# A change to a kernel

A Trainium2 kernel in Tile. Each change is traced through the code before it is run; then its result is given, and at the end why.

## The inputs

From the reference program:

~~~python
D_MODEL = 1024
BATCH = 1
SEQ = 512
DEPTH = 2
GROUP_W = D_MODEL // 2
HEAD_DIM = 64
N_HEADS = GROUP_W // HEAD_DIM
D_MIX = 3 * GROUP_W
NORM_EPS = 1e-6
DECAY_LORA = 64
ICL_LORA = 64
RWKV_IN = 3 * GROUP_W + DECAY_LORA + ICL_LORA
GN_EPS = 64e-5
CONV_W = 4
LRU_C = 8.0
Q_LORA = D_MODEL // 4
KV_LORA = D_MODEL // 8
QK_NOPE = 64
QK_ROPE = 32
V_DIM = HEAD_DIM
ROPE_BASE = 10000.0
Q_BLOCK = 128
SPLITS = (RWKV_IN, GROUP_W, GROUP_W, GROUP_W, Q_LORA, KV_LORA, QK_ROPE, GROUP_W)
D_IN = RWKV_IN + GROUP_W + GROUP_W + GROUP_W + Q_LORA + KV_LORA + QK_ROPE + GROUP_W
kernel_name = "hybrid_rwkv7_rglru_mla_heads"
~~~

The reference program's inputs, by name, type and shape:

~~~text
x: float32 [1, 512, 1024]
ln_g: float32 [2, 1024]
w_in: float32 [2, 1024, 4128]
rwkv_mu: float32 [2, 1664]
rwkv_w0: float32 [2, 512]
rwkv_w2: float32 [2, 64, 512]
rwkv_a0: float32 [2, 512]
rwkv_a2: float32 [2, 64, 512]
rwkv_k_k: float32 [2, 512]
rwkv_k_a: float32 [2, 512]
rwkv_r_k: float32 [2, 8, 64]
rwkv_lnx_g: float32 [2, 512]
rwkv_lnx_b: float32 [2, 512]
lru_conv_w: float32 [2, 4, 512]
lru_conv_b: float32 [2, 512]
lru_ga_w: float32 [2, 8, 64, 64]
lru_ga_b: float32 [2, 512]
lru_gx_w: float32 [2, 8, 64, 64]
lru_gx_b: float32 [2, 512]
lru_lam: float32 [2, 512]
lru_out_g: float32 [2, 512]
mla_q_norm_g: float32 [2, 256]
mla_w_uq: float32 [2, 256, 768]
mla_kv_norm_g: float32 [2, 128]
mla_w_ukv: float32 [2, 128, 1024]
mla_out_g: float32 [2, 512]
w_out: float32 [2, 1536, 1024]
final_g: float32 [1024]
~~~

## The kernel

This version passes the check below. Parts that the changes do not touch are left out, as marked.

~~~python
from contextlib import ExitStack
import concourse.bass as bass
import concourse.tile as tile
from concourse import mybir
from concourse._compat import with_exitstack
F32 = mybir.dt.float32
F32R = mybir.dt.float32r
BF16 = mybir.dt.bfloat16
I32 = mybir.dt.int32
AF = mybir.ActivationFunctionType
ALU = mybir.AluOpType
AX = mybir.AxisListType
PSUM = bass.MemoryType.PSUM
T = 512
D = 1024
DEPTH = 2
NH = 8
EPS = 1e-6
GN_EPS = 64e-5
LAT = 416
NEG = -1e30
EH = 0.6065306597126334
_VEC = [
    ("mu", 13), ("w0", 4), ("a0", 4), ("k_k", 4), ("k_a", 4), ("r_k", 4), ("lnx_g", 4), ("lnx_b", 4),
    ("cw", 16), ("cb", 4), ("ga_b", 4), ("gx_b", 4), ("lam", 4), ("out_g", 4), ("mla_g", 4), ("qn_g", 2), ("kvn_g", 1),
]
VO = {}
_o = 0
for _n, _c in _VEC:
    VO[_n] = _o
    _o += _c
NV = _o
_CST = [("ident", 128), ("bones", 128), ("amask", 128), ("cen", 128), ("kcos", 128), ("ksin", 128)]
CO = {}
_o = 0
for _n, _c in _CST:
    CO[_n] = (_o, _o + _c)
    _o += _c
NCST = _o
@with_exitstack
def body(ctx, tc, x, wc, wl, wo, w2a2, gagx, wuq, wukv, vec, ln_g, fin_g, cst, out, depth=DEPTH):
    nc = tc.nc
    V, A, G = nc.vector, nc.scalar, nc.gpsimd
    P1 = ctx.enter_context(tc.tile_pool(name="p1", bufs=1))
    SB = ctx.enter_context(tc.tile_pool(name="sb", bufs=1))
    PS = ctx.enter_context(tc.tile_pool(name="ps", bufs=1, space=PSUM))
    DR = ctx.enter_context(tc.tile_pool(name="dr", bufs=1, space=bass.MemoryType.DRAM))
    cnt = [0]
    WA, WB, WC, WD = 1000, 2, 3, 4
    def tl(tag, shape, dt=F32, bufs=1):
        cnt[0] += 1
        return SB.tile(list(shape), dt, tag=tag, name=f"{tag}_{cnt[0]}", bufs=bufs)
    def g2(shape=(128, 512)):
        return tl("g2", shape, F32, bufs=11)
    def c2(shape=(128, 512), dt=F32):
        return tl("c2", shape, dt, bufs=8)
    def c4(shape, dt=F32):
        return tl("c4", shape, dt, bufs=10)
    def c8(shape):
        return tl("c8", shape, F32, bufs=1)
    def am(shape):
        return tl("am", shape, F32, bufs=2)
    def sm(shape):
        return tl("sm", shape, F32, bufs=24)
    def ps(shape=(128, 512)):
        cnt[0] += 1
        return PS.tile(list(shape), F32, tag="ps", name=f"ps_{cnt[0]}", bufs=2)
    def ck(shape=(128, 512)):
        cnt[0] += 1
        return PS.tile(list(shape), F32, tag="ck", name=f"ck_{cnt[0]}", bufs=2)
    def acc(shape=(128, 512)):
        cnt[0] += 1
        return PS.tile(list(shape), F32, tag="acc", name=f"acc_{cnt[0]}", bufs=4)
    def spill():
        cnt[0] += 1
        return DR.tile([128, 512], F32, name=f"dr_{cnt[0]}")
    last = [None]
    cur = [None]
    SETS = {"S": "sigmoid_and_others", "E": "natural_log_exp_and_others", "Q": "sqrt_and_others"}
    NOSYNC = mybir.DependencyInfo(mybir.DependencyClass.NoSync, mybir.DependencyReason.DATA)
    def chained(ins):
        ins = getattr(ins, "ins", ins)
        if last[0] is not None:
            tc.add_manual_dep(ins, last[0].name, NOSYNC, reason="table order")
        last[0] = ins
    class Ordered:
        last = None
        on = False
        def keep(self):
            self.on, self.last = True, None
        def free(self):
            self.on = False
        def queue(self, ins):
            ins = getattr(ins, "ins", ins)
            if self.on:
                if self.last is not None:
                    tc.add_manual_dep(ins, self.last.name, NOSYNC, reason="issue order")
                self.last = ins
        def matmul(self, *a, **kw):
            self.queue(nc.tensor.matmul(*a, **kw))
        def transpose(self, *a, **kw):
            self.queue(nc.tensor.transpose(*a, **kw))
    PE = Ordered()
    def act(out, in_, func, **kw):
        st = {AF.Sigmoid: "S", AF.Tanh: "S", AF.Sqrt: "Q"}.get(func, "E")
        if cur[0] != st:
            chained(A.preload_act_table_set(SETS[st]))
            cur[0] = st
        chained(A.activation(out=out, in_=in_, func=func, **kw))
    def copy(out, in_, **kw):
        A.activation(out=out, in_=in_, func=AF.Copy, **kw)
    C = P1.tile([128, NCST], F32, name="C")
# ... lines 113 to 115 left out
    def norm_gains(g):
        gb = c4([128, D])
        nc.sync.dma_start(out=gb, in_=g.partition_broadcast(128))
        return gb
    def x_load(tt):
        h[tt] = c4([128, D])
        for n in range(2):
            (nc.sync, nc.scalar)[n].dma_start(out=h[tt][:, n * 512:(n + 1) * 512], in_=hsrc[tt, n])
    x_load(0)
    nc.sync.dma_start(out=C[:, 0:128], in_=cst[:, 0:128])
    grow = c4([1, D])
    nc.sync.dma_start(out=grow, in_=ln_g[0:1, :])
    vecs = P1.tile([128, DEPTH, NV], F32, name="vecs")
    nc.sync.dma_start(out=vecs, in_=vec)
    for tt in range(1, 4):
        x_load(tt)
    nc.sync.dma_start(out=C[:, 128:NCST], in_=cst[:, 128:NCST])
    def cc(n):
        return C[:, CO[n][0]:CO[n][1]]
    ident, bones, amask, cen = cc("ident"), cc("bones"), cc("amask"), cc("cen")
    kcos = cc("kcos").rearrange("p (n c) -> p n c", n=4)
    ksin = cc("ksin").rearrange("p (n c) -> p n c", n=4)
    identb = P1.tile([128, 128], BF16, name="identb")
    cmaskb = P1.tile([128, 128], BF16, name="cmaskb")
    cmk = g2([128, 128])
    nc.sync.dma_start(out=cmk, in_=cst[:, NCST + 1024:NCST + 1152])
    ones2 = P1.tile([128, 2], F32, name="ones2")
    G.memset(ones2, 1.0)
    smask = P1.tile([128, 8, 64], F32, name="smask")
    G.memset(smask, 1.0)
    G.memset(smask[:, :, 0:1], 0.0)
    omu = P1.tile([128, DEPTH, 13], F32, name="omu")
    def rsqrt(ms, shape, tag=None):
        y, t = [tl(tag, shape, bufs=2) if tag else sm(shape) for _ in range(2)]
        V.tensor_scalar(out=y.bitcast(I32), in0=ms.bitcast(I32), scalar1=1, scalar2=None, op0=ALU.logical_shift_right)
        V.tensor_scalar(out=y.bitcast(I32), in0=y.bitcast(I32), scalar1=-1.0, scalar2=float(0x5F3759DF), op0=ALU.mult, op1=ALU.add)
        for _ in range(3):
            V.tensor_tensor(out=t, in0=y, in1=y, op=ALU.mult)
            V.scalar_tensor_tensor(out=t, in0=t, scalar=-0.5, in1=ms, op0=ALU.mult, op1=ALU.mult)
            V.scalar_tensor_tensor(out=y, in0=t, scalar=1.5, in1=y, op0=ALU.add, op1=ALU.mult)
        return y
    def f(ap):
        return ap.bitcast(F32)
    def split(src, H, L, eng_l=None):
        copy(H, src)
        return (eng_l or V).tensor_tensor(out=L, in0=src, in1=f(H), op=ALU.subtract)
    wn = [0]
    wmod = [4]
    def weights(src, n=512):
        raw = tl("wr", [128, n], F32, bufs=3)
        nc.sync.dma_start(out=raw, in_=src)
        H = tl("wH", [128, n], F32R, bufs=4)
        L = tl("wL", [128, n], F32R, bufs=4)
        wn[0] += 1
        split(raw, H, L, V if wn[0] % wmod[0] == 0 else G)
        return H, L
    def mm3(o, a, b, start, stop):
        PE.matmul(o, a[0], b[0], start=start, stop=False)
        PE.matmul(o, a[0], b[1], start=False, stop=False)
        PE.matmul(o, a[1], b[0], start=False, stop=stop)
    def h_half(tt, n):
        if n == 0:
            hss[tt] = sm([128, 2])
        junk = g2()
        A.activation(out=junk, in_=h[tt][:, n * 512:(n + 1) * 512], func=AF.Square, scale=1.0 / 32.0, accum_out=hss[tt][:, n:n + 1])
    def h_rstd(tt):
        ms = sm([128, 1])
        V.scalar_tensor_tensor(out=ms, in0=hss[tt][:, 0:1], scalar=EPS, in1=hss[tt][:, 1:2], op0=ALU.add, op1=ALU.add)
        y, t = sm([128, 1]), sm([128, 1])
        act(y, ms, AF.Ln)
        act(y, y, AF.Exp, scale=-0.5)
        V.tensor_tensor(out=t, in0=y, in1=y, op=ALU.mult)
        V.scalar_tensor_tensor(out=t, in0=t, scalar=-0.5, in1=ms, op0=ALU.mult, op1=ALU.mult)
        V.scalar_tensor_tensor(out=y, in0=t, scalar=1.5, in1=y, op0=ALU.add, op1=ALU.mult)
        return y
    sp8 = P1.tile([128, DEPTH, 4], F32, name="sp8")
    nsp8 = P1.tile([128, DEPTH, 4], F32, name="nsp8")
# ... lines 193 to 195 left out
        V.scalar_tensor_tensor(out=l0, in0=lam, scalar=-1.0, in1=lam, op0=ALU.mult, op1=ALU.min)
        act(l1, l0, AF.Exp)
        V.tensor_scalar(out=l2, in0=l1, scalar1=2.0, scalar2=None, op0=ALU.add)
        V.reciprocal(out=l3, in_=l2)
        V.tensor_tensor(out=l1, in0=l1, in1=l3, op=ALU.mult)
        V.tensor_tensor(out=l2, in0=l1, in1=l1, op=ALU.mult)
        V.tensor_scalar(out=l3, in0=l2, scalar1=1.0 / 17.0, scalar2=1.0 / 15.0, op0=ALU.mult, op1=ALU.add)
# ... lines 203 to 205 left out
        V.tensor_tensor(out=l3, in0=l3, in1=l1, op=ALU.mult)
        V.tensor_scalar(out=l0, in0=lam, scalar1=-1.0, scalar2=0.0, op0=ALU.mult, op1=ALU.max)
        V.scalar_tensor_tensor(out=l0, in0=l3, scalar=2.0, in1=l0, op0=ALU.mult, op1=ALU.add)
        V.tensor_scalar(out=sp8, in0=l0, scalar1=8.0, scalar2=None, op0=ALU.mult)
        V.tensor_scalar(out=nsp8, in0=l0, scalar1=-8.0, scalar2=None, op0=ALU.mult)
    def norm_start(l, gb):
        xn[l] = (tl("xH", [128, 8, T], F32R), tl("xL", [128, 8, T], F32R), gb)
    def norm_gain(l, tt, n):
        hg[tt, n] = g2()
        (G, V)[n].tensor_tensor(out=hg[tt, n], in0=h[tt][:, n * 512:(n + 1) * 512], in1=xn[l][2][:, n * 512:(n + 1) * 512], op=ALU.mult)
    def norm_tile(l, tt):
        xH, xL, _ = xn[l]
        dg = tl("xt", [128, 128])
        V.tensor_scalar(out=dg, in0=ident, scalar1=h_rstd(tt), scalar2=None, op0=ALU.mult)
# ... lines 220 to 227 left out
    def final_tile(tt):
        rs = h_rstd(tt)
        for n in range(2):
            y = hg[tt, n]
            if n:
                V.tensor_scalar(out=y, in0=y, scalar1=rs, scalar2=None, op0=ALU.mult)
            else:
                copy(y, y, scale=rs)
            (nc.sync, nc.scalar)[n].dma_start(out=ov[:, tt, n * 512:(n + 1) * 512], in_=y)
    def one_layer(l):
        def vc(n, j):
            o = VO[n] + j
            return vecs[:, l, o:o + 1]
        xH, xL, _ = xn[l]
        def xk(k):
            return xH[:, k, :], xL[:, k, :]
        def proj(j, halves=False):
            if halves:
                o = acc()
                W = [weights(wc[l, j, :, 4 * hf:4 * hf + 4, :].rearrange("p k c -> p (k c)")) for hf in range(2)]
# ... lines 248 to 258 left out
        def proj_parts(j):
            o = acc()
            def part(hf):
                H, L = weights(wc[l, j, :, 4 * hf:4 * hf + 4, :].rearrange("p k c -> p (k c)"))
                for k in range(4):
                    s = slice(k * 128, (k + 1) * 128)
                    kk = 4 * hf + k
                    mm3(o, (H[:, s], L[:, s]), xk(kk), kk == 0, kk == 7)
            return o, [lambda: part(0), lambda: part(1)]
        def gate_raw(j, o=None):
            o = o or proj(j)
            z = g2()
            copy(z, o)
            return z
        def silu(z):
            s = g2()
            act(s, z, AF.Sigmoid)
            G.tensor_tensor(out=z, in0=z, in1=s, op=ALU.mult)
            return z
        def gate(j, o=None):
            return silu(gate_raw(j, o))
        def token_sums(sq):
            o = ck([128, 8])
            for tt in range(4):
                PE.matmul(o[:, 2 * tt:2 * tt + 2], sq[:, tt * 128:(tt + 1) * 128], ones2, start=True, stop=True)
            return o
        def mix_rstd(s):
            ms = sm([128, 8])
            V.tensor_scalar(out=ms, in0=s, scalar1=1.0 / 512.0, scalar2=EPS, op0=ALU.mult, op1=ALU.add)
            return rsqrt(ms, [128, 8])
        def ysplit(y, eng=None):
            t = c4([128, 2, T], F32R)
            split(y, t[:, 0, :], t[:, 1, :], eng or V)
            return t
        def out_proj(m, y, rs, final):
            if final:
                if l + 1 < depth:
                    norm_start(l + 1, norm_gains(ln_g[l + 1]))
                else:
                    xn[depth] = (None, None, norm_gains(fin_g))
            for n in range(2):
                hps, os = {}, {}
                def start(tt):
                    hps[tt] = tl("hp", [128, 512], bufs=3)
                    nc.sync.dma_start(out=hps[tt], in_=hsrc[tt, n])
                    os[tt] = acc()
                def mm(tt, k, W):
                    c = slice(tt * 128, (tt + 1) * 128)
                    mm3(os[tt], (y[k][:, 0, c], y[k][:, 1, c]), W, k == 0, k == 3)
                def finish(tt):
                    o, hp = os[tt], hps[tt]
                    if final and n == 0:
                        h[tt] = c4([128, D])
                    hv = h[tt][:, n * 512:(n + 1) * 512] if final else hp
                    if rs is None:
                        V.tensor_tensor(out=hv, in0=o, in1=hp, op=ALU.add)
                    else:
                        V.scalar_tensor_tensor(out=hv, in0=o, scalar=rs[:, 2 * tt:2 * tt + 1], in1=hp, op0=ALU.mult, op1=ALU.add)
                    if not final or l + 1 < depth:
                        hd = spill()
                        nc.sync.dma_start(out=hd, in_=hv)
                        hsrc[tt, n] = hd
                    if final:
                        h_half(tt, n)
                        norm_gain(l + 1, tt, n)
                        if n == 1:
                            norm_tile(l + 1, tt) if l + 1 < depth else final_tile(tt)
                if final and n == 1:
                    W = [weights(wo[l, m, n, :, k, :]) for k in range(4)]
                    for tt in range(4):
                        start(tt)
                        for k in range(4):
                            mm(tt, k, W[k])
                        finish(tt)
                else:
                    for tt in range(4):
                        start(tt)
                    for k in range(4):
                        W = weights(wo[l, m, n, :, k, :])
                        for tt in range(4):
                            mm(tt, k, W)
                    for tt in range(4):
                        finish(tt)
        wmod[0] = WD
        def mixed(j, halves=False):
            o = proj(j, halves)
            pd = tl("hp", [128, T + 1], bufs=3)
            G.memset(pd[:, 0:1], 0.0)
            copy(pd[:, 1:T + 1], o, scale=vc("mu", j))
            m = g2()
            V.scalar_tensor_tensor(out=m, in0=o, scalar=omu[:, l, j:j + 1], in1=pd[:, 0:T], op0=ALU.mult, op1=ALU.add)
            return m
        w2, wa = c4([128, 2, T], F32R), c4([128, 2, T], F32R)
        wf = g2()
        nc.sync.dma_start(out=wf, in_=w2a2[l])
        split(wf, w2[:, 0, :], w2[:, 1, :], G)
        m = mixed(12, True)
        act(m[0:64, :], m[0:64, :], AF.Tanh)
        split(m, wa[:, 0, :], wa[:, 1, :])
        AM = [am([128, 32, 128]) for _ in range(2)]
        UV = tl("UV", [128, 4, 8, 128])
        PC = tl("PC", [128, 4, 8], bufs=2)
        BT, AR, AT, bonus = [], [], [], []
        def ch8(ap):
            return ap.rearrange("p (c s) -> p c s", c=8)
        def ch42(ap, par):
            return ap.rearrange("p (c e s) -> p c e s", c=4, e=2)[:, :, par, :]
        for grp in range(2):
            sig = {}
            for p in (2 * grp, 2 * grp + 1):
                c = slice(p * 128, (p + 1) * 128)
                for n, rr in (("w0", slice(0, 64)), ("a0", slice(64, 128))):
                    o = ps()
                    mm3(o, (w2[rr, 0, c], w2[rr, 1, c]), (wa[rr, 0, :], wa[rr, 1, :]), True, True)
                    s = g2()
                    act(s, o, AF.Sigmoid, bias=vc(n, p))
                    sig[n, p] = s
            for p in (2 * grp, 2 * grp + 1):
                r, k, v = mixed(p, p == 0), mixed(4 + p), mixed(8 + p)
                cl, a = sig["w0", p], sig["a0", p]
                V.tensor_tensor_scan(out=cl, data0=smask.rearrange("p c s -> p (c s)"), data1=cl, initial=0.0, op0=ALU.mult, op1=ALU.add)
                pw = g2([128, 8, 65])
                G.memset(pw[:, :, 0:1], 1.0)
                act(pw[:, :, 1:65], ch8(cl), AF.Exp, scale=-EH)
                Q = cl
                act(Q, cl, AF.Exp, scale=EH)
                sq = c2()
                A.activation(out=sq, in_=k, func=AF.Square, scale=vc("k_k", p))
                o = ps()
                PE.matmul(o, bones, sq, start=True, stop=True)
                V.tensor_scalar(out=sq, in0=o, scalar1=1e-24, scalar2=None, op0=ALU.max)
                y, t = g2(), c2()
# ... lines 391 to 400 left out
                V.scalar_tensor_tensor(out=b, in0=kk, scalar=256.0, in1=a, op0=ALU.mult, op1=ALU.mult)
                V.tensor_scalar(out=a, in0=a, scalar1=1.0, scalar2=vc("k_a", p), op0=ALU.subtract, op1=ALU.mult)
                V.scalar_tensor_tensor(out=k, in0=a, scalar=1.0, in1=k, op0=ALU.add, op1=ALU.mult)
                G.tensor_tensor(out=ch8(ar[:, 1, :]), in0=ch8(r), in1=pw[:, :, 1:65], op=ALU.mult)
                copy(PC[:, p, :], pw[:, :, 64])
                bk = c4([128, 8, 2, 64])
                for par in range(2):
                    G.tensor_tensor(out=bk[:, par::2, par, :], in0=ch42(b, par), in1=ch42(Q, par), op=ALU.mult)
                    G.tensor_tensor(out=bk[:, par::2, 1 - par, :], in0=ch42(k, par), in1=ch42(Q, par), op=ALU.mult)
                bo = r
                V.scalar_tensor_tensor(out=bo, in0=r, scalar=vc("r_k", p), in1=k, op0=ALU.mult, op1=ALU.mult)
                o = ps()
                PE.matmul(o, bones, bo, start=True, stop=True)
                V.tensor_tensor(out=bo, in0=o, in1=v, op=ALU.mult)
                A.activation(out=bo, in_=bo, func=AF.Identity, bias=vc("lnx_b", p))
                bd = spill()
                nc.sync.dma_start(out=bd, in_=bo)
                bonus.append(bd)
                for par in range(2):
                    for e in range(2):
                        rr = slice(e * 64, (e + 1) * 64)
                        o = ps([128, 4, 128])
                        for cp in range(4):
                            ch = 2 * cp + par
                            PE.matmul(o[:, cp, :].rearrange("p (x s) -> p x s", x=2), bk[rr, ch, :, :].rearrange("p x s -> p (x s)"),
                                      ar[rr, :, ch * 64:(ch + 1) * 64], start=True, stop=True)
                        V.tensor_tensor(out=AM[par][:, p * 8 + e * 4:p * 8 + e * 4 + 4, :], in0=o,
                                        in1=amask.unsqueeze(1).to_broadcast([128, 4, 128]), op=ALU.mult)
                o = ps()
                for cp in range(4):
                    PE.transpose(o[:, cp * 128:(cp + 1) * 128], ar[:, 0, cp * 128:(cp + 1) * 128], ident)
                at = c2([128, 4, 128])
                copy(at.rearrange("p a b -> p (a b)"), o)
                AT.append(at)
                bt = c4([128, 8, 128])
                for j in range(2):
                    o = ps()
                    for i in range(4):
                        PE.transpose(o[:, i * 128:(i + 1) * 128], bk[:, 4 * j + i, :, :].rearrange("p x s -> p (x s)"), ident)
                    copy(bt[:, 4 * j:4 * j + 4, :].rearrange("p a b -> p (a b)"), o)
                BT.append(bt)
                o = ps([128, 4, 128])
                for cp in range(4):
                    PE.matmul(o[64:128, cp, :], v[:, (2 * cp) * 64:(2 * cp + 1) * 64], cen, start=True, stop=True)
                    PE.matmul(o[0:64, cp, :], v[:, (2 * cp + 1) * 64:(2 * cp + 2) * 64], cen, start=True, stop=True)
                copy(UV[64:128, p, 0::2, :], o[64:128])
                copy(UV[0:64, p, 1::2, :], o[0:64])
                AR.append(ar)
        if l == 0:
            decay_rates()
        wmod[0] = WA
        gza = []
        for p in range(4):
            z = gate(13 + p)
            zd = spill()
            nc.sync.dma_start(out=zd, in_=z)
            gza.append(zd)
        gz = [gate(21 + j) for j in range(2)]
        yb = []
        stb = {}
        gw = tl("w2", [128, 2, 4, 64])
        nc.sync.dma_start(out=gw, in_=gagx[l])
        st = {}
        def lru_a(*js, o=None):
            for j in js:
                o = o or proj(17 + j)
                ub = g2([128, T + 3])
                G.memset(ub[:, 0:3], 0.0)
                copy(ub[:, 3:], o)
                xc = g2()
                A.activation(out=xc, in_=o, func=AF.Identity, scale=vc("cw", 12 + j), bias=vc("cb", j))
                for t in range(3):
                    V.scalar_tensor_tensor(out=xc, in0=ub[:, t:t + T], scalar=vc("cw", 4 * t + j), in1=xc, op0=ALU.mult, op1=ALU.add)
                gt = []
                for w in range(2):
                    o = ps()
                    for e in range(2):
                        hr = slice(64 * e, 64 * e + 64)
                        PE.matmul(o[hr, :], gw[hr, w, j, :], xc[hr, :], start=True, stop=True)
                    s = g2()
                    act(s, o, AF.Sigmoid, bias=vc("gx_b" if w else "ga_b", j))
                    gt.append(s)
                G.tensor_tensor(out=gt[1], in0=gt[1], in1=xc, op=ALU.mult)
                th = g2()
                act(th, gt[0], AF.Tanh, scale=sp8[:, l, j:j + 1])
                st[j] = (gt[0], gt[1], th)
                o = None
        def lru_b(*js):
            for j in js:
                a, bx, th = st[j]
                act(a, a, AF.Exp, scale=nsp8[:, l, j:j + 1])
                a2 = g2()
                G.tensor_tensor(out=a2, in0=a, in1=a, op=ALU.mult)
                V.scalar_tensor_tensor(out=a2, in0=a2, scalar=1.0, in1=th, op0=ALU.add, op1=ALU.mult)
                V.tensor_scalar(out=a2, in0=a2, scalar1=1.0e-34, scalar2=None, op0=ALU.max)
                st[j] += (a2,)
            for j in js:
                a, bx, th, a2 = st[j]
                act(a2, a2, AF.Sqrt)
                G.tensor_tensor(out=bx, in0=bx, in1=a2, op=ALU.mult)
                hs = th
                V.tensor_tensor_scan(out=hs, data0=a, data1=bx, initial=0.0, op0=ALU.mult, op1=ALU.add)
                sq = a2
                if j == 0:
                    stb[0] = tl("sqn", [128, T])
                    A.activation(out=stb[0], in_=hs, func=AF.Square)
                else:
                    A.activation(out=sq, in_=hs, func=AF.Square)
                    G.tensor_tensor(out=stb[0], in0=stb[0], in1=sq, op=ALU.add)
                V.scalar_tensor_tensor(out=hs, in0=hs, scalar=vc("out_g", j), in1=gz[j], op0=ALU.mult, op1=ALU.mult)
                yb.append(hs)
        X = c4([128, 32, 32])
        for q in range(4):
            par, blk = q // 2, q % 2
            rows = slice(32 * q, 32 * q + 32)
            V.transpose(out=X[rows].rearrange("p t s -> p (t s)"), in_=AM[par][rows, :, blk * 32:(blk + 1) * 32].rearrange("p s t -> p t s"))
        tm = tl("xt", [128, 240])
        for k in range(1, 31):
            n = 31 - k
            tv = tm[:, 0:n * k].rearrange("p (t s) -> p t s", t=n)
            V.tensor_tensor(out=tv, in0=X[:, k + 1:32, k:k + 1].to_broadcast([128, n, k]),
                            in1=X[:, k:k + 1, 0:k].to_broadcast([128, n, k]), op=ALU.mult)
            V.tensor_tensor(out=X[:, k + 1:32, 0:k], in0=X[:, k + 1:32, 0:k], in1=tv, op=ALU.add)
        V.memset(X.rearrange("p t s -> p (t s)")[:, 0:1024:33], 1.0)
        X1 = c4([128, 32, 32])
        V.transpose(out=X1.rearrange("p s y -> p (s y)"), in_=X.rearrange("p t s -> p s t"))
        TT = c8([128, 64, 32])
        for q in range(4):
            par, blk = q // 2, q % 2
            rows = slice(32 * q, 32 * q + 32)
            if blk == 1:
                G.memset(TT[rows, 0:32, :], 0.0)
            V.transpose(out=TT[rows, blk * 32:(blk + 1) * 32, :].rearrange("p t s -> p (t s)"), in_=X[rows].rearrange("p t s -> p (t s)"))
        PE.keep()
        gz.append(gate(23))
        PX = {}
        def fill(n):
            if n % 2 == 0:
                PX[n // 2] = proj_parts((24, 17, 18, 19)[n // 2])
            PX[n // 2][1][n % 2]()
            if n == 1:
                gz.append(gate(24, PX[0][0]))
            elif n % 2 and n < 6:
                PE.free()
                lru_a(n // 2 - 1, o=PX[n // 2][0])
                PE.on = True
        for hf in range(2):
            go = ck([128, 16, 32])
            for i in range(16):
                for par in range(2):
                    r0 = slice(64 * par, 64 * par + 32)
                    r1 = slice(64 * par + 32, 64 * par + 64)
                    sy = 16 * hf + i
                    PE.matmul(go[r1, i, :], AM[par][r0, sy, 32:64], X1[r0, :, sy], start=True, stop=True)
            gs = c2([128, 16, 32])
            for par in range(2):
                r1 = slice(64 * par + 32, 64 * par + 64)
                copy(gs[r1], go[r1])
            fill(hf)
            xo = ck([128, 32, 16])
            for i in range(16):
                for par in range(2):
                    r0 = slice(64 * par, 64 * par + 32)
                    r1 = slice(64 * par + 32, 64 * par + 64)
                    PE.matmul(xo[r0, :, i], gs[r1, i, :], TT[r1, 32:64, 16 * hf + i], start=True, stop=True)
            for par in range(2):
                r0 = slice(64 * par, 64 * par + 32)
                copy(TT[r0, 32:64, 16 * hf:16 * hf + 16], xo[r0])
        wmod[0] = WB
        U0 = [c4([128, 2, 8, 64]) for _ in range(2)]
        for p in range(4):
            o = ck([128, 8, 64])
            for e in range(2):
                for cp in range(4):
                    for par in range(2):
                        kr_ = slice(64 * (1 - par), 64 * (1 - par) + 64)
                        ur = slice(64 * par, 64 * par + 64)
                        PE.matmul(o[ur, e * 4 + cp, :], AM[par][kr_, p * 8 + e * 4 + cp, 0:64], UV[kr_, p, 2 * cp + par, e * 64:(e + 1) * 64],
                                  start=True, stop=True)
            t = c2([128, 8, 64])
            copy(t, o)
            fill(2 + p)
            o = ck([128, 8, 64])
            for i in range(8):
                for par in range(2):
                    ur = slice(64 * par, 64 * par + 64)
                    PE.matmul(o[ur, i, :], TT[ur, :, p * 8 + i], t[ur, i, :], start=True, stop=True)
            copy(U0[p // 2][:, p % 2, :, :], o)
        WT = {}
        for hf in range(2):
            o = [ck([128, 2, 4, 64]) for _ in range(2)]
            for pp in range(2):
                for cp in range(4):
                    for par, e in ((0, 0), (1, 1), (0, 1), (1, 0)):
                        ur = slice(64 * par, 64 * par + 64)
                        hr = slice(64 * e, 64 * e + 64)
                        PE.matmul(o[par][hr, pp, cp, :], AT[2 * hf + pp][ur, cp, e * 64:(e + 1) * 64],
                                  TT[ur, :, (2 * hf + pp) * 8 + e * 4 + cp], start=True, stop=True)
            for par in range(2):
                WT[hf, par] = c2([128, 2, 4, 64])
                copy(WT[hf, par], o[par])
            fill(6 + hf)
        PE.free()
        lru_b(0, 1)
        S = c8([128, 8, 4, 64])
        G.memset(S[:, 0, :, :], 0.0)
        for ch in range(8):
            cp, par = ch // 2, ch % 2
            ur = slice(64 * par, 64 * par + 64)
            for e in range(2):
                hr = slice(64 * e, 64 * e + 64)
                uo = ck([128, 4, 64])
                for p in range(4):
                    PE.matmul(uo[ur, p, :], WT[p // 2, par][hr, p % 2, cp, :], S[hr, ch, p, :], start=True, stop=True)
                for hf in range(2):
                    V.tensor_tensor(out=UV[ur, 2 * hf:2 * hf + 2, ch, e * 64:(e + 1) * 64], in0=uo[ur, 2 * hf:2 * hf + 2, :],
                                    in1=U0[hf][ur, :, e * 4 + cp, :], op=ALU.add)
            if ch < 7:
                so = ck([128, 4, 64])
                for p in range(4):
                    for e in range(2):
                        hr = slice(64 * e, 64 * e + 64)
                        hc = slice(e * 64, (e + 1) * 64)
                        PE.matmul(so[hr, p, :], BT[p][:, ch, hc], UV[:, p, ch, hc], start=True, stop=True)
                sn = S[:, ch + 1, :, :]
                V.tensor_tensor(out=sn, in0=so, in1=S[:, ch, :, :], op=ALU.add)
                V.tensor_tensor(out=sn, in0=sn, in1=PC[:, :, ch:ch + 1].to_broadcast([128, 4, 64]), op=ALU.mult)
        yts = []
        vr = tl("vr", [128, 4, 4, 2])
        for cp in range(4):
            yt = c2([128, 4, 2, 64])
            sq = c2([128, 4, 2, 64])
            for e in range(2):
                yo = ck([128, 4, 64])
                hr = slice(64 * e, 64 * e + 64)
                hc = slice(e * 64, (e + 1) * 64)
                for p in range(4):
                    for par in range(2):
                        ch = 2 * cp + par
                        ur = slice(64 * par, 64 * par + 64)
                        PE.matmul(yo[ur, p, :], AR[p][hr, 1, ch * 64:(ch + 1) * 64], S[hr, ch, p, :], start=True, stop=False)
                    for par in range(2):
                        ch = 2 * cp + par
                        ur = slice(64 * par, 64 * par + 64)
                        PE.matmul(yo[ur, p, :], AM[par][:, p * 8 + e * 4 + cp, 64:128], UV[:, p, ch, hc], start=False, stop=True)
                V.tensor_copy(out=yt[:, :, e, :], in_=yo)
                A.activation(out=sq[:, :, e, :], in_=yo, func=AF.Square)
            V.tensor_reduce(out=vr[:, cp, :, :], in_=sq, axis=AX.X, op=ALU.add)
            yts.append(yt)
        V.tensor_scalar(out=vr, in0=vr, scalar1=1.0 / 64.0, scalar2=GN_EPS, op0=ALU.mult, op1=ALU.add)
        rs = rsqrt(vr, [128, 4, 4, 2], "vr2")
        for cp in range(4):
            V.tensor_tensor(out=yts[cp], in0=yts[cp], in1=rs[:, cp].unsqueeze(3).to_broadcast([128, 4, 2, 64]), op=ALU.mult)
        lru_a(2, o=PX[3][0])
        lru_a(3)
        lru_b(2, 3)
        rsb = mix_rstd(token_sums(stb[0]))
        yb = [ysplit(y) for y in yb]
        wmod[0] = WC
        lat = [acc([128, LAT]) for tt in range(4)]
        for kk in range(8):
            W = weights(wl[l, :, kk, :], LAT)
# ... lines 663 to 666 left out
        for tt in range(4):
            q = g2([128, 448])
            copy(q[:, 0:LAT], lat[tt])
            ln_t.append(q)
        lat = ln_t
        gzc = [gate(25 + p) for p in range(4)]
        lst = sm([128, 4, 2])
        for tt in range(4):
            j1 = g2([128, 256])
            A.activation(out=j1, in_=lat[tt][:, 0:256], func=AF.Square, scale=1.0 / 16.0, accum_out=lst[:, tt, 0:1])
            A.activation(out=j1[:, 0:128], in_=lat[tt][:, 256:384], func=AF.Square, scale=1.0 / 8.0, accum_out=lst[:, tt, 1:2])
        ms = sm([128, 4, 2])
        V.tensor_scalar(out=ms[:, :, 0:1], in0=lst[:, :, 0:1], scalar1=EPS, scalar2=None, op0=ALU.add)
        V.tensor_scalar(out=ms[:, :, 1:2], in0=lst[:, :, 1:2], scalar1=0.5, scalar2=EPS, op0=ALU.mult, op1=ALU.add)
        rl = rsqrt(ms, [128, 4, 2])
        for tt in range(4):
            q = ln_t[tt]
            V.tensor_scalar(out=q[:, 0:256], in0=lat[tt][:, 0:256], scalar1=rl[:, tt, 0:1], scalar2=None, op0=ALU.mult)
            V.tensor_scalar(out=q[:, 256:384], in0=lat[tt][:, 256:384], scalar1=rl[:, tt, 1:2], scalar2=None, op0=ALU.mult)
            a, b = tl("ro", [128, 32], bufs=4), tl("ro", [128, 32], bufs=4)
            V.tensor_tensor(out=a, in0=lat[tt][:, 384:416], in1=kcos[:, tt, :], op=ALU.mult)
            for d in range(2):
                V.tensor_tensor(out=b[:, 16 * d:16 * d + 16], in0=lat[tt][:, 400 - 16 * d:416 - 16 * d], in1=ksin[:, tt, 16 * d:16 * d + 16], op=ALU.mult)
            for d in range(2):
                V.tensor_tensor(out=q[:, 384 + 32 * d:416 + 32 * d], in0=a, in1=b, op=ALU.add)
        latT = []
        for s in range(3):
            p = ps()
            for tt in range(4):
                PE.transpose(p[:, tt * 128:(tt + 1) * 128], ln_t[tt][:, s * 128:(s + 1) * 128], ident)
            H, L = c2(dt=F32R), c2(dt=F32R)
            gv = vc("qn_g", s) if s < 2 else vc("kvn_g", 0)
            copy(H, p, scale=gv)
            V.scalar_tensor_tensor(out=L, in0=p, scalar=gv, in1=f(H), op0=ALU.mult, op1=ALU.subtract)
            latT.append((H, L))
        kr = ps()
        for tt in range(4):
            PE.transpose(kr[0:64, tt * 128:(tt + 1) * 128], ln_t[tt][:, 384:448], ident)
        ya = []
        for p in range(4):
            bo, zz = g2(), g2()
            nc.sync.dma_start(out=bo, in_=bonus[p])
            nc.sync.dma_start(out=zz, in_=gza[p])
            G.tensor_tensor(out=bo, in0=bo, in1=zz, op=ALU.mult)
            o = ps()
            for cp in range(4):
                PE.transpose(o[:, cp * 128:(cp + 1) * 128], yts[cp][:, p, :, :].rearrange("p a b -> p (a b)"), ident)
            V.scalar_tensor_tensor(out=zz, in0=o, scalar=vc("lnx_g", p), in1=zz, op0=ALU.mult, op1=ALU.mult)
            V.tensor_tensor(out=zz, in0=zz, in1=bo, op=ALU.add)
            ya.append(ysplit(zz))
        out_proj(1, yb, rsb, False)
        K2 = am([128, 4, 2, T])
        WK = weights(wukv[l, :, 0:512])
        for p in range(4):
            o = ps()
            s = slice(p * 128, (p + 1) * 128)
            mm3(o, (WK[0][:, s], WK[1][:, s]), latT[2], True, True)
            copy(K2[0:64, p, 0, :], o[0:64, :])
            copy(K2[64:128, p, 1, :], o[64:128, :])
            if p == 0:
                copy(K2[64:128, 0, 0, :], kr[0:64, :])
                copy(K2[0:64, 0, 1, :], kr[0:64, :])
            else:
                V.tensor_copy(out=K2[64:128, p, 0, :], in_=K2[64:128, 0, 0, :])
                V.tensor_copy(out=K2[0:64, p, 1, :], in_=K2[0:64, 0, 1, :])
        uvt = tl("UV", [128, 2, 2048])
        Vt = uvt[:, 0, :].rearrange("p (t h i) -> p t h i", t=4, h=8)
        PT = uvt[:, 1, :].rearrange("p (k t) -> p k t", k=4)
        WV = weights(wukv[l, :, 512:1024])
        for tt in range(4):
            c = slice(tt * 128, (tt + 1) * 128)
            o = ps()
            mm3(o, (latT[2][0][:, c], latT[2][1][:, c]), WV, True, True)
            copy(Vt[:, tt, :, :].rearrange("p h i -> p (h i)"), o)
        qtab = c4([128, 2, T])
        nc.sync.dma_start(out=qtab, in_=cst[:, NCST:NCST + 1024].rearrange("p (e t) -> p e t", e=2))
        qT = am([128, 8, T])
        for hh in range(2):
            WQ = [weights(wuq[l, hh, :, k, :]) for k in range(2)]
# ... lines 746 to 803 left out
    for tt in range(4):
# ... lines 805 to 808 left out
        if tt == 3:
            with tc.issue_after(getattr(last_v, "ins", last_v)):
                V.tensor_scalar(out=omu, in0=vecs[:, :, 0:13], scalar1=-1.0, scalar2=1.0, op0=ALU.mult, op1=ALU.add)
                V.tensor_copy(out=cmaskb, in_=cmk)
                V.tensor_copy(out=identb, in_=ident)
    for l in range(depth):
        one_layer(l)
def _constants():
    import numpy as np
    f32 = np.float32
    p = np.arange(128)
    ident = np.eye(128, dtype=f32)
    bones = (p[:, None] // 64 == p[None, :] // 64).astype(f32)
    s = p[:, None] % 64
    t = p[None, :] % 64
    amask = np.where(p[None, :] < 64, s < t, s <= t).astype(f32)
    cmask = np.where(p[None, :] <= p[:, None], 0.0, NEG).astype(f32)
    inv = (f32(10000.0) ** (-np.arange(16, dtype=f32) * f32(2.0) / f32(32.0))).astype(f32)
    ang = np.arange(T, dtype=f32)[:, None] * inv[None, :]
    cos, sin = np.cos(ang).astype(f32), np.sin(ang).astype(f32)
    c2, s2 = np.concatenate([cos, cos], 1), np.concatenate([-sin, sin], 1)
    sc = f32(96.0 ** -0.5)
    qt = np.empty((128, 2, T), f32)
    qt[0:64, 0] = sc
    qt[64:96, 0] = c2.T * sc
    qt[96:128, 0] = s2.T * sc
    qt[64:128, 1] = sc
    qt[0:32, 1] = c2.T * sc
    qt[32:64, 1] = s2.T * sc
    kc = c2.reshape(4, 128, 32).transpose(1, 0, 2).reshape(128, 128)
    ks = s2.reshape(4, 128, 32).transpose(1, 0, 2).reshape(128, 128)
    parts = {"ident": ident, "bones": bones, "amask": amask, "cen": ident - bones / f32(64.0), "kcos": kc, "ksin": ks}
    return np.ascontiguousarray(np.concatenate([parts[n] for n, _ in _CST] + [qt.reshape(128, 1024), cmask], axis=1))
def _layout(i):
    import numpy as np
    i = {k: np.asarray(v) for k, v in i.items()}
    w = i["w_in"]
    L = DEPTH
    cols = np.concatenate([np.arange(0, 1664), np.arange(1664, 3200), np.arange(3616, 4128)])
    wc = w[:, :, cols].reshape(L, 8, 128, 29, 128).transpose(0, 3, 2, 1, 4)
    lc = np.arange(3200, 3616)
    wl = w[:, :, lc].reshape(L, 8, 128, LAT).transpose(0, 2, 1, 3)
    wo = i["w_out"].reshape(L, 3, 4, 128, 2, 512).transpose(0, 1, 4, 3, 2, 5)
    w2a2 = np.concatenate([i["rwkv_w2"], i["rwkv_a2"]], axis=1)
    gg = np.stack([i["lru_ga_w"], i["lru_gx_w"]], axis=1).reshape(L, 2, 4, 128, 64).transpose(0, 3, 1, 2, 4)
    uq = i["mla_w_uq"].reshape(L, 2, 128, 8, 96)
    hc = []
    for h in range(8):
        n, r = np.arange(64), np.arange(64, 96)
        sw = np.concatenate([r[16:], r[:16]])
        o = np.concatenate([n, r, sw]) if h % 2 == 0 else np.concatenate([r, sw, n])
        hc.append(uq[:, :, :, h, :][..., o])
    uq = np.stack(hc, axis=3).reshape(L, 2, 128, 2, 4, 128).transpose(0, 3, 2, 1, 4, 5).reshape(L, 2, 128, 2, 512)
    ukv = i["mla_w_ukv"].reshape(L, 128, 8, 128)
    ukv = np.concatenate([ukv[..., :64].reshape(L, 128, 512), ukv[..., 64:].reshape(L, 128, 512)], axis=2)
    def ch(a, n):
        return a.reshape(L, n, 128).transpose(2, 0, 1)
    vs = {
        "mu": ch(i["rwkv_mu"], 13), "w0": ch(i["rwkv_w0"], 4), "a0": ch(i["rwkv_a0"], 4), "k_k": ch(i["rwkv_k_k"], 4),
        "k_a": ch(i["rwkv_k_a"], 4), "r_k": ch(i["rwkv_r_k"].reshape(L, 512), 4), "lnx_g": ch(i["rwkv_lnx_g"], 4),
        "lnx_b": ch(i["rwkv_lnx_b"], 4), "cw": ch(i["lru_conv_w"].reshape(L, 2048), 16), "cb": ch(i["lru_conv_b"], 4),
        "ga_b": ch(i["lru_ga_b"], 4), "gx_b": ch(i["lru_gx_b"], 4), "lam": ch(i["lru_lam"], 4), "out_g": ch(i["lru_out_g"], 4),
        "mla_g": ch(i["mla_out_g"], 4), "qn_g": ch(i["mla_q_norm_g"], 2), "kvn_g": ch(i["mla_kv_norm_g"], 1),
    }
    vec = np.concatenate([vs[n] for n, _ in _VEC], axis=2)
    arrays = {
        "x": i["x"][0], "wc": wc, "wl": wl, "wo": wo, "w2a2": w2a2, "gagx": gg, "wuq": uq, "wukv": ukv, "vec": vec,
        "ln_g": i["ln_g"], "fin_g": i["final_g"], "cst": _constants(),
    }
    return {k: np.ascontiguousarray(v) for k, v in arrays.items()}
_ORDER = ["x", "wc", "wl", "wo", "w2a2", "gagx", "wuq", "wukv", "vec", "ln_g", "fin_g", "cst"]
def kernel(**inputs):
# ... lines 881 to 888 left out
    for name in _ORDER:
        a = lay[name]
        arrays[f"in_{name}_dram"] = a
        args.append(nc.dram_tensor(f"in_{name}_dram", a.shape, _mybir.dt.from_np(a.dtype), kind="ExternalInput").ap())
    args.append(nc.dram_tensor("out_0_dram", (T, D), F32, kind="ExternalOutput").ap())
# ... lines 894 to 898 left out
~~~

## The check

Each version is built for the chip and then run in the instruction-level simulator with its race detector on. The run must end, and the outputs must be finite and agree with the reference within bounds. A version can fail by a data race, a semaphore race, a deadlock, NaN or inf, wrong values, a read of memory that it has not written, or a refusal by the build. The simulator fills memory that was never written with NaN and refuses most reads of bytes that still belong to an earlier tile. Tile gives a tile its slot at its first write; tiles of one tag take their slots in the order in which the code first writes them, while other ready work may be reordered; a deadlock over slots is found when the kernel is built.

## Change 1, to the kernel above

~~~diff
--- before.py
+++ after.py
@@ -30,7 +30,7 @@
     VO[_n] = _o
     _o += _c
 NV = _o
-_CST = [("ident", 128), ("bones", 128), ("amask", 128), ("cen", 128), ("kcos", 128), ("ksin", 128)]
+_CST = [("ident", 128), ("bones", 128), ("amask", 128), ("cen", 128)]
 CO = {}
 _o = 0
 for _n, _c in _CST:
@@ -53,7 +53,7 @@
     def g2(shape=(128, 512)):
         return tl("g2", shape, F32, bufs=11)
     def c2(shape=(128, 512), dt=F32):
-        return tl("c2", shape, dt, bufs=8)
+        return tl("c2", shape, dt, bufs=7)
     def c4(shape, dt=F32):
         return tl("c4", shape, dt, bufs=10)
     def c8(shape):
@@ -133,12 +133,10 @@
     def cc(n):
         return C[:, CO[n][0]:CO[n][1]]
     ident, bones, amask, cen = cc("ident"), cc("bones"), cc("amask"), cc("cen")
-    kcos = cc("kcos").rearrange("p (n c) -> p n c", n=4)
-    ksin = cc("ksin").rearrange("p (n c) -> p n c", n=4)
     identb = P1.tile([128, 128], BF16, name="identb")
     cmaskb = P1.tile([128, 128], BF16, name="cmaskb")
     cmk = g2([128, 128])
-    nc.sync.dma_start(out=cmk, in_=cst[:, NCST + 1024:NCST + 1152])
+    nc.sync.dma_start(out=cmk, in_=cst[:, NCST + 1280:NCST + 1408])
     ones2 = P1.tile([128, 2], F32, name="ones2")
     G.memset(ones2, 1.0)
     smask = P1.tile([128, 8, 64], F32, name="smask")
@@ -358,7 +356,7 @@
         AM = [am([128, 32, 128]) for _ in range(2)]
         UV = tl("UV", [128, 4, 8, 128])
         PC = tl("PC", [128, 4, 8], bufs=2)
-        BT, AR, AT, bonus = [], [], [], []
+        BT, AR, bonus = [], [], []
         def ch8(ap):
             return ap.rearrange("p (c s) -> p c s", c=8)
         def ch42(ap, par):
@@ -426,12 +424,6 @@
                                       ar[rr, :, ch * 64:(ch + 1) * 64], start=True, stop=True)
                         V.tensor_tensor(out=AM[par][:, p * 8 + e * 4:p * 8 + e * 4 + 4, :], in0=o,
                                         in1=amask.unsqueeze(1).to_broadcast([128, 4, 128]), op=ALU.mult)
-                o = ps()
-                for cp in range(4):
-                    PE.transpose(o[:, cp * 128:(cp + 1) * 128], ar[:, 0, cp * 128:(cp + 1) * 128], ident)
-                at = c2([128, 4, 128])
-                copy(at.rearrange("p a b -> p (a b)"), o)
-                AT.append(at)
                 bt = c4([128, 8, 128])
                 for j in range(2):
                     o = ps()
@@ -536,11 +528,11 @@
         PX = {}
         def fill(n):
             if n % 2 == 0:
-                PX[n // 2] = proj_parts((24, 17, 18, 19)[n // 2])
+                PX[n // 2] = proj_parts((24, 17, 18)[n // 2])
             PX[n // 2][1][n % 2]()
             if n == 1:
                 gz.append(gate(24, PX[0][0]))
-            elif n % 2 and n < 6:
+            elif n % 2:
                 PE.free()
                 lru_a(n // 2 - 1, o=PX[n // 2][0])
                 PE.on = True
@@ -567,7 +559,7 @@
                 r0 = slice(64 * par, 64 * par + 32)
                 copy(TT[r0, 32:64, 16 * hf:16 * hf + 16], xo[r0])
         wmod[0] = WB
-        U0 = [c4([128, 2, 8, 64]) for _ in range(2)]
+        R0 = [c4([128, 2, 8, 64]) for _ in range(2)]
         for p in range(4):
             o = ck([128, 8, 64])
             for e in range(2):
@@ -577,44 +569,34 @@
                         ur = slice(64 * par, 64 * par + 64)
                         PE.matmul(o[ur, e * 4 + cp, :], AM[par][kr_, p * 8 + e * 4 + cp, 0:64], UV[kr_, p, 2 * cp + par, e * 64:(e + 1) * 64],
                                   start=True, stop=True)
-            t = c2([128, 8, 64])
-            copy(t, o)
+            copy(R0[p // 2][:, p % 2, :, :], o)
             fill(2 + p)
-            o = ck([128, 8, 64])
-            for i in range(8):
-                for par in range(2):
-                    ur = slice(64 * par, 64 * par + 64)
-                    PE.matmul(o[ur, i, :], TT[ur, :, p * 8 + i], t[ur, i, :], start=True, stop=True)
-            copy(U0[p // 2][:, p % 2, :, :], o)
-        WT = {}
-        for hf in range(2):
-            o = [ck([128, 2, 4, 64]) for _ in range(2)]
-            for pp in range(2):
-                for cp in range(4):
-                    for par, e in ((0, 0), (1, 1), (0, 1), (1, 0)):
-                        ur = slice(64 * par, 64 * par + 64)
-                        hr = slice(64 * e, 64 * e + 64)
-                        PE.matmul(o[par][hr, pp, cp, :], AT[2 * hf + pp][ur, cp, e * 64:(e + 1) * 64],
-                                  TT[ur, :, (2 * hf + pp) * 8 + e * 4 + cp], start=True, stop=True)
-            for par in range(2):
-                WT[hf, par] = c2([128, 2, 4, 64])
-                copy(WT[hf, par], o[par])
-            fill(6 + hf)
         PE.free()
         lru_b(0, 1)
-        S = c8([128, 8, 4, 64])
-        G.memset(S[:, 0, :, :], 0.0)
+        yts = []
+        vr = tl("vr", [128, 4, 4, 2])
+        S = [None] * 8
         for ch in range(8):
             cp, par = ch // 2, ch % 2
             ur = slice(64 * par, 64 * par + 64)
+            rt = None
+            if ch:
+                rt = c2([128, 2, 4, 64])
+                for e in range(2):
+                    hr = slice(64 * e, 64 * e + 64)
+                    uo = ck([128, 4, 64])
+                    for p in range(4):
+                        PE.matmul(uo[ur, p, :], AR[p][hr, 0, ch * 64:(ch + 1) * 64], S[ch][hr, p, :], start=True, stop=True)
+                    for hf in range(2):
+                        V.tensor_tensor(out=rt[ur, e, 2 * hf:2 * hf + 2, :], in0=uo[ur, 2 * hf:2 * hf + 2, :],
+                                        in1=R0[hf][ur, :, e * 4 + cp, :], op=ALU.add)
+            to = ck([128, 2, 4, 64])
             for e in range(2):
-                hr = slice(64 * e, 64 * e + 64)
-                uo = ck([128, 4, 64])
                 for p in range(4):
-                    PE.matmul(uo[ur, p, :], WT[p // 2, par][hr, p % 2, cp, :], S[hr, ch, p, :], start=True, stop=True)
-                for hf in range(2):
-                    V.tensor_tensor(out=UV[ur, 2 * hf:2 * hf + 2, ch, e * 64:(e + 1) * 64], in0=uo[ur, 2 * hf:2 * hf + 2, :],
-                                    in1=U0[hf][ur, :, e * 4 + cp, :], op=ALU.add)
+                    r = rt[ur, e, p, :] if ch else R0[p // 2][ur, p % 2, e * 4 + cp, :]
+                    PE.matmul(to[ur, e, p, :], TT[ur, :, p * 8 + e * 4 + cp], r, start=True, stop=True)
+            copy(UV[ur, :, ch, 0:64], to[ur, 0])
+            V.tensor_copy(out=UV[ur, :, ch, 64:128], in_=to[ur, 1])
             if ch < 7:
                 so = ck([128, 4, 64])
                 for p in range(4):
@@ -622,12 +604,15 @@
                         hr = slice(64 * e, 64 * e + 64)
                         hc = slice(e * 64, (e + 1) * 64)
                         PE.matmul(so[hr, p, :], BT[p][:, ch, hc], UV[:, p, ch, hc], start=True, stop=True)
-                sn = S[:, ch + 1, :, :]
-                V.tensor_tensor(out=sn, in0=so, in1=S[:, ch, :, :], op=ALU.add)
-                V.tensor_tensor(out=sn, in0=sn, in1=PC[:, :, ch:ch + 1].to_broadcast([128, 4, 64]), op=ALU.mult)
-        yts = []
-        vr = tl("vr", [128, 4, 4, 2])
-        for cp in range(4):
+                sn = S[ch + 1] = tl("S", [128, 4, 64], bufs=3)
+                pc = PC[:, :, ch:ch + 1].to_broadcast([128, 4, 64])
+                if ch:
+                    V.tensor_tensor(out=sn, in0=so, in1=S[ch], op=ALU.add)
+                    V.tensor_tensor(out=sn, in0=sn, in1=pc, op=ALU.mult)
+                else:
+                    V.tensor_tensor(out=sn, in0=so, in1=pc, op=ALU.mult)
+            if par == 0:
+                continue
             yt = c2([128, 4, 2, 64])
             sq = c2([128, 4, 2, 64])
             for e in range(2):
@@ -635,14 +620,15 @@
                 hr = slice(64 * e, 64 * e + 64)
                 hc = slice(e * 64, (e + 1) * 64)
                 for p in range(4):
-                    for par in range(2):
-                        ch = 2 * cp + par
-                        ur = slice(64 * par, 64 * par + 64)
-                        PE.matmul(yo[ur, p, :], AR[p][hr, 1, ch * 64:(ch + 1) * 64], S[hr, ch, p, :], start=True, stop=False)
-                    for par in range(2):
-                        ch = 2 * cp + par
-                        ur = slice(64 * par, 64 * par + 64)
-                        PE.matmul(yo[ur, p, :], AM[par][:, p * 8 + e * 4 + cp, 64:128], UV[:, p, ch, hc], start=False, stop=True)
+                    for q in range(2):
+                        c = 2 * cp + q
+                        uq = slice(64 * q, 64 * q + 64)
+                        if c:
+                            PE.matmul(yo[uq, p, :], AR[p][hr, 1, c * 64:(c + 1) * 64], S[c][hr, p, :], start=True, stop=False)
+                    for q in range(2):
+                        c = 2 * cp + q
+                        uq = slice(64 * q, 64 * q + 64)
+                        PE.matmul(yo[uq, p, :], AM[q][:, p * 8 + e * 4 + cp, 64:128], UV[:, p, c, hc], start=c == 0, stop=True)
                 V.tensor_copy(out=yt[:, :, e, :], in_=yo)
                 A.activation(out=sq[:, :, e, :], in_=yo, func=AF.Square)
             V.tensor_reduce(out=vr[:, cp, :, :], in_=sq, axis=AX.X, op=ALU.add)
@@ -651,7 +637,7 @@
         rs = rsqrt(vr, [128, 4, 4, 2], "vr2")
         for cp in range(4):
             V.tensor_tensor(out=yts[cp], in0=yts[cp], in1=rs[:, cp].unsqueeze(3).to_broadcast([128, 4, 2, 64]), op=ALU.mult)
-        lru_a(2, o=PX[3][0])
+        lru_a(2)
         lru_a(3)
         lru_b(2, 3)
         rsb = mix_rstd(token_sums(stb[0]))
@@ -670,6 +656,9 @@
             ln_t.append(q)
         lat = ln_t
         gzc = [gate(25 + p) for p in range(4)]
+        ktab = tl("xt", [128, 2, 4, 32])
+        nc.sync.dma_start(out=ktab, in_=cst[:, NCST + 1024:NCST + 1280].rearrange("p (e n c) -> p e n c", e=2, n=4))
+        kcos, ksin = ktab[:, 0], ktab[:, 1]
         lst = sm([128, 4, 2])
         for tt in range(4):
             j1 = g2([128, 256])
@@ -837,8 +826,8 @@
     qt[32:64, 1] = s2.T * sc
     kc = c2.reshape(4, 128, 32).transpose(1, 0, 2).reshape(128, 128)
     ks = s2.reshape(4, 128, 32).transpose(1, 0, 2).reshape(128, 128)
-    parts = {"ident": ident, "bones": bones, "amask": amask, "cen": ident - bones / f32(64.0), "kcos": kc, "ksin": ks}
-    return np.ascontiguousarray(np.concatenate([parts[n] for n, _ in _CST] + [qt.reshape(128, 1024), cmask], axis=1))
+    parts = {"ident": ident, "bones": bones, "amask": amask, "cen": ident - bones / f32(64.0)}
+    return np.ascontiguousarray(np.concatenate([parts[n] for n, _ in _CST] + [qt.reshape(128, 1024), kc, ks, cmask], axis=1))
 def _layout(i):
     import numpy as np
     i = {k: np.asarray(v) for k, v in i.items()}
~~~

### Trace

1. Hunks in order.
- `_CST` loses kcos and ksin, so NCST goes 768 to 512 and C shrinks by 1024 B.
- Tag c2 goes from 8 to 7 slots.
- The kcos/ksin views of C go, and the cmk source moves to NCST+1280.
- AT goes (four c2 tiles and their ps transposes).
- `fill` has three projections.
- U0 becomes R0, holding the unsolved right side. WT goes.
- S becomes eight tiles of a new tag with 3 slots, and rt (c2) and `to` (ck) are new.
- The output part moves inside the chunk loop, with `start=c == 0`.
- `lru_a(2)` runs its own projection.
- ktab is new in tag xt. The host table is reordered.

2. Constant table. The columns are now ident, bones, amask, cen (512), qt (1024), kc (128), ks (128), cmask (128). qtab still reads NCST to NCST+1024, which is qt. ktab reads NCST+1024 to NCST+1280, 256 columns = 2·4·32, so e=0 is kc and e=1 is ks. cmk reads NCST+1280 to NCST+1408, the last 128. `C[:, 128:NCST]` loads 384 columns. All offsets match.

3. ktab's slot. xt has one buffer. Its printed users are dg (norm_tile) and tm (the inverse); both are finished before ktab or come in the next norm. The rope lines `kcos[:, tt, :]` and `ksin[:, tt, 16 * d:...]` read [128, 32] and [128, 16] out of [128, 4, 32], after the DMA. The dependency is on a tracked tile.

4. Space, bytes per partition, before.
- g2 11·2080=22880; c2 16384; c4 40960; c8 8192; am 32768; sm 768.
- xH+xL 32768; wr 6144; wH+wL 16384; UV 16384; PC 256; hp 6240.
- w2 2048; sqn 2048; vr and vr2 384; ro 512; xt 960.
- The pool p1 is about 6528.

The sum is 212608 against about 208 KiB. The change is S +3072, C −1024, c2 −2048, xt 960 to 1024 = +64: net +64, giving 212672. That leaves about 160 B, less whatever the left-out lines allocate. The printed total fits; unseen small tiles are a residual risk.

5. Is the algebra the same? Before, WT[d,t] = sum_s AT[s,d]·TT[s,t], then u = WTᵀS + TTᵀr0. Now uo = AR[p][hr, 0, ch]ᵀ·S = A·S on rows ur. rt adds R0, and `to` = TTᵀ(A·S + r0). AT was the transpose of `ar[:, 0, ...]`, whose columns 128cp+64par are chunk ch. The TT index `p * 8 + e * 4 + cp` is the one the old solve used (i = 4e+cp). Equal in exact arithmetic, and all fp32.

6. Chunk loop by hand.
- ch=0: cp=0, par=0, ur=0:64, rt absent. r is `R0[p // 2][ur, p % 2, e * 4 + cp, :]`, written by the full 128-partition copy. UV[0:64, :, 0, :] gets u, while rows 64:128 already hold v from `UV[64:128, p, 0::2, :]`. S[1] = so·PC, right for S[0]=0.
- ch=1: rt[64:128] is written for both e and all p before the solve reads only those rows. S[2] is written, then the output for cp=0.
- ch=4: S[4] is read by uo and by the add into S[5].
- ch=7: no new S; the output reads S[6] and S[7].

No unwritten half of rt or `to` is read.

7. Do three S slots suffice? At ch=3, S[4] is written while the output still needs S[2] and S[3]: live 2, 3, 4. At ch=5 live 4, 5, 6, and S[7] at ch=6 comes after the cp=2 output, with 6 and 7 needed. The maximum is three, so there is no slot cycle.

8. PSUM flags in yo. At cp=0, q=0 has no S matmul; its UV matmul has start=True on partitions 0:64. The q=1 pair starts on 64:128 and accumulates there. The skill page "PSUM — Partial Sum Buffer" says first_mm clears bits over the bank × the quadrants written, so the 0:64 start does not clear 64:128's open group. For the next p, the earlier p's groups are closed, and only bits are cleared, not data. Correct.

9. Bank conflicts. ScalarE reads `to[ur, 0]` and VectorE reads `to[ur, 1]` in one bank and the same quadrants, which would collide on hardware if concurrent. Tile serializes two engines on one bank of a tensor, so an edge closes it. Row tiles: uo is allocated per e, so only rows hr write it; `to` uses only rows ur. No two row tiles share either bank. VectorE has one PSUM input in each new op, and the SBUF copies stay on their own partitions.

10. c4 and c8. AR (its channel 0 now read late) was already held until the outputs. R0 replaces U0, taking slots X and X1 leave. TT stays in c8 through the loop, and S no longer wants that slot. X1's last read precedes R0's second use. No new holder.

11. fill. Calls are 0,1 from the hf loop and 2..5 from the p loop. PX[0]=24 (gate), PX[1]=17 at n=3 gives lru_a(0), PX[2]=18 at n=5 gives lru_a(1). No fill(6) remains. `lru_a(2)` calls proj(19), lru_a(3) proj(20). gz has four entries. PE order edges stay in code order, and no ordered matmul waits on a later one: ck readers are ScalarE copies.

12. c2 with 7 slots. In the chunk loop at cp=3: three yts + yt + sq + rt = 6. In the group loop AT's holders are gone. Later yts (4) and latT (6) make 10, more than 7 and also more than the former 8. With 8, the fifth latT tile onward already needed yts released by the ya transposes, yet that version builds, so those transposes must get ahead of the latT ones; they need only yts and a ps bank, ready much earlier. Once yts are gone, latT needs 6 of 7. This does not prove 7 in every order, and the left-out attention lines may take more c2. It stays the main doubt.

13. Weighing. Values, indices, flags and S lifetimes close. Two doubts remain, both on resources: c2 at 7 slots (a deadlock at build) and about 160 B of printed slack. The riskiest new access is S[2]/S[3] read after S[4] is written, closed by `bufs=3`. The forecast is a pass.

Verdict before the run: it passes the check (chance of passing: 80 in 100).

### Result

The version deadlocked.

~~~text
DeadlockException: Deadlock detected!
Tile g2_593_3120 (needed by I-3122, InstDMACopy from kernel.py::698) is waiting for a slot of tag 'g2' of pool 'sb' (bufs=11); all of that tag's slots are held by g2_521_2828, g2_522_2830, g2_523_2832, g2_524_2834, g2_532_2873, g2_541_2916, g2_550_2958, g2_559_3000, g2_588_3104, g2_589_3105, g2_592_3119.
Tile c2_583_3087 (needed by I-3089, InstTensorScalarPtr from kernel.py::689) is waiting for a slot of tag 'c2' of pool 'sb' (bufs=7); all of that tag's slots are held by c2_403_2117, c2_419_2226, c2_435_2343, c2_449_2448, c2_579_3077, c2_580_3078, c2_582_3086.
Tile ps_587_3099 (needed by I-3100, InstMatmult from kernel.py::102) is waiting for a slot of tag 'ps' of pool 'ps' (bufs=2); all of that tag's slots are held by ps_581_3081, ps_584_3090.
Tile wH_681_3471 (needed by I-3473, InstActivation from kernel.py::111) is waiting for a slot of tag 'wH' of pool 'sb' (bufs=4); all of that tag's slots are held by wH_654_3359, wH_662_3398, wH_671_3427, wH_674_3433.
Tile wr_861_4067 (needed by I-4068, InstDMACopy from kernel.py::164) is waiting for a slot of tag 'wr' of pool 'sb' (bufs=3); all of that tag's slots are held by wr_680_3469, wr_683_3475, wr_858_4049.
Tile hp_856_4046 (needed by I-4047, InstDMACopy from kernel.py::301) is waiting for a slot of tag 'hp' of pool 'sb' (bufs=3); all of that tag's slots are held by hp_850_4037, hp_852_4040, hp_854_4043.
If the tiles on a line above must be live at the same time, raise bufs= for their tag or give some of them another tag.
  line 883, in kernel: with _tile.TileContext(nc) as tc:
~~~

## Trying a fix

Step 12 named the c2 count as a doubt, but trusted the ya transposes to get ahead. The message shows they did not. Four yts (c2_403, c2_419, c2_435, c2_449) and latT's c2_579, c2_580, c2_582 fill seven slots, so the second L, c2_583, waits. Its source ps_581 stays held; ps_584, source of the third pair, needs two more c2 tiles. Both ps slots are therefore held, kr (ps_587) waits, and the ya transposes, which alone release yts, follow it in the same tag. The g2_593 wait is downstream in that loop. `bufs=7` set it off. A repair must release yts before latT takes slots. Ten c2 slots would exceed step 4's printed slack, so the ya loop moves before latT.

~~~diff
--- before.py
+++ after.py
@@ -679,4 +679,16 @@
             for d in range(2):
                 V.tensor_tensor(out=q[:, 384 + 32 * d:416 + 32 * d], in0=a, in1=b, op=ALU.add)
+        ya = []
+        for p in range(4):
+            bo, zz = g2(), g2()
+            nc.sync.dma_start(out=bo, in_=bonus[p])
+            nc.sync.dma_start(out=zz, in_=gza[p])
+            G.tensor_tensor(out=bo, in0=bo, in1=zz, op=ALU.mult)
+            o = ps()
+            for cp in range(4):
+                PE.transpose(o[:, cp * 128:(cp + 1) * 128], yts[cp][:, p, :, :].rearrange("p a b -> p (a b)"), ident)
+            V.scalar_tensor_tensor(out=zz, in0=o, scalar=vc("lnx_g", p), in1=zz, op0=ALU.mult, op1=ALU.mult)
+            V.tensor_tensor(out=zz, in0=zz, in1=bo, op=ALU.add)
+            ya.append(ysplit(zz))
         latT = []
         for s in range(3):
@@ -692,16 +704,4 @@
         for tt in range(4):
             PE.transpose(kr[0:64, tt * 128:(tt + 1) * 128], ln_t[tt][:, 384:448], ident)
-        ya = []
-        for p in range(4):
-            bo, zz = g2(), g2()
-            nc.sync.dma_start(out=bo, in_=bonus[p])
-            nc.sync.dma_start(out=zz, in_=gza[p])
-            G.tensor_tensor(out=bo, in0=bo, in1=zz, op=ALU.mult)
-            o = ps()
-            for cp in range(4):
-                PE.transpose(o[:, cp * 128:(cp + 1) * 128], yts[cp][:, p, :, :].rearrange("p a b -> p (a b)"), ident)
-            V.scalar_tensor_tensor(out=zz, in0=o, scalar=vc("lnx_g", p), in1=zz, op0=ALU.mult, op1=ALU.mult)
-            V.tensor_tensor(out=zz, in0=zz, in1=bo, op=ALU.add)
-            ya.append(ysplit(zz))
         out_proj(1, yb, rsb, False)
         K2 = am([128, 4, 2, T])
~~~

The ya transposes now need only finished yts and a ps bank, and they release four c2 slots before latT takes six of seven. In g2, ln_t and gzc hold eight, leaving three for bo and zz; in c4, yb and ya need eight of ten. Values and space are unchanged. The left-out attention lines may still want more than seven c2 slots, and the roughly 160 B of printed slack remains a doubt. A pass is likely. Chance of passing: 80 in 100.

The patched version passed the check.

The run confirms that moving the ya loop ahead of latT cures the deadlock for the check; the patched version was not run on a chip. The try's "A repair must release yts before latT takes slots" is too strong: with eight c2 slots the kernel before the change built with latT first. Here an eighth slot was not run, and its 2048 B exceed the printed slack of about 160 B. With the patch, latT's PSUM tiles queue behind ya's and its loads.

## Why change 1 failed

The check's text gives the rule: tiles of one tag are first written in code order. Before the change the eighth c2 slot took the L of s=1, which freed a ps slot for `kr`. Its K2 copies write regions of their own, so they likely drained it early and left that slot to the ya transposes, although the H and L of s=2 still waited.

On a chip. The build stops while the instructions are being ordered, so no program exists and nothing reaches a chip.

The trace in hindsight. Step 12 held the doubt but set against it "those transposes must get ahead of the latT ones; they need only yts and a ps bank". That inferred an order from the passing build. All these tiles share `tag="ps"` with `bufs=2`, and the three of latT and `kr` came earlier in the code, so no ya transpose could overtake them. Filling the slots by hand shows that the eighth c2 tile is the one on which the release of ps_581 depends, and behind it `kr` and every ya transpose.

Step 1 miscounts: S[0] stays None and only `S[ch + 1]` for ch < 7 is allocated, so the new tag has seven tiles, not eight. The other doubt, space, did not stop the patched version: it leaves every tile size and buffer count as it was, and step 4's printed sum recounts to 212672.

To carry over. When a tag loses a slot or gains a tile, fill its slots by hand wherever long-lived tiles meet new ones, and follow each release through the other tags in code order. An instruction that would release a tile, but that makes the first write of another tile, must wait until the earlier tiles of that other tile's tag have had their first writes.
